# A change to a kernel

A Trainium2 kernel in Tile for eight cores. Each change is traced through the code before it is run; then its result is given, and at the end why.

## The inputs

From the reference program:

~~~python
D_MODEL = 1024
BATCH = 1
SEQ = 256
DEPTH = 2
GRID_W = 64
CTX_LEN = 256
MLA_HEADS = 8
QK_NOPE = 64
QK_ROPE = 32
V_DIM = 64
Q_LORA = 256
KV_LORA = 128
Q_BLOCK = 128
ROPE_BASE = 10000.0
ATTN_SCALE = (QK_NOPE + QK_ROPE) ** -0.5
ATTN_W = MLA_HEADS * V_DIM
POOL_WINDOWS = (2, 4, 8, 16)
POOL_GROUPS = 4
POOL_W = D_MODEL // 2
POOL_GC = POOL_W // POOL_GROUPS
IN_W = Q_LORA + KV_LORA + QK_ROPE + POOL_W
IN_SPLITS = (Q_LORA, Q_LORA + KV_LORA, Q_LORA + KV_LORA + QK_ROPE)
MIX_W = ATTN_W + POOL_W
FNET_GROUPS = 4
FNET_GC = D_MODEL // FNET_GROUPS
D_FF_DENSE = 2816
N_EXPERTS = 8
TOP_K = 2
D_FF_EXPERT = 3584
N_EVEN = (DEPTH + 1) // 2
N_ODD = DEPTH // 2
EPS = 1e-6
kernel_name = "hybrid_mla_pool_fnet_moe_prefix_dit"
_drawn_inputs = setup_float32
def setup_float32(seed: int = 0) -> dict:
    key = jax.random.key(0)
    ks = iter(jax.random.split(key, 32))
    D = D_MODEL
    HQ = MLA_HEADS * (QK_NOPE + QK_ROPE)
    HKV = MLA_HEADS * (QK_NOPE + V_DIM)
    def nrm(shape, scale):
        return jax.random.normal(next(ks), shape, jnp.float32) * scale
    return {
        "x": nrm((BATCH, SEQ, D), 1.0),
        "c": nrm((BATCH, D), 1.0),
        "ctx": nrm((BATCH, CTX_LEN, D), 1.0),
        "c_ctx": nrm((D,), 1.0),
        "ada_w": nrm((DEPTH, D, 6 * D), 0.5 * D ** -0.5),
        "ada_b": nrm((DEPTH, 6 * D), 0.02),
        "norm_mix_g": 1.0 + nrm((DEPTH, D), 0.02),
        "norm_ffn_g": 1.0 + nrm((DEPTH, D), 0.02),
        "mix_in_w": nrm((N_EVEN, D, IN_W), D ** -0.5),
        "cq_norm_g": 1.0 + nrm((N_EVEN, Q_LORA), 0.02),
        "ckv_norm_g": 1.0 + nrm((N_EVEN, KV_LORA), 0.02),
        "w_uq": nrm((N_EVEN, Q_LORA, HQ), Q_LORA ** -0.5),
        "w_ukv": nrm((N_EVEN, KV_LORA, HKV), KV_LORA ** -0.5),
        "pool_w": nrm((N_EVEN, POOL_GROUPS, POOL_GC, POOL_GC), POOL_GC ** -0.5),
        "pool_scale": 1.0 + nrm((N_EVEN, POOL_W), 0.02),
        "mix_out_w": nrm((N_EVEN, MIX_W, D), MIX_W ** -0.5),
        "ffn_w1": nrm((N_EVEN, D, D_FF_DENSE), D ** -0.5),
        "ffn_w3": nrm((N_EVEN, D, D_FF_DENSE), D ** -0.5),
        "ffn_w2": nrm((N_EVEN, D_FF_DENSE, D), D_FF_DENSE ** -0.5),
        "fnet_out_w": nrm((N_ODD, D, D), D ** -0.5),
        "router_w": nrm((N_ODD, D, N_EXPERTS), D ** -0.5),
        "moe_w1": nrm((N_ODD, N_EXPERTS, D, D_FF_EXPERT), D ** -0.5),
        "moe_w3": nrm((N_ODD, N_EXPERTS, D, D_FF_EXPERT), D ** -0.5),
        "moe_w2": nrm((N_ODD, N_EXPERTS, D_FF_EXPERT, D), D_FF_EXPERT ** -0.5),
        "final_g": 1.0 + nrm((D,), 0.02),
    }
def setup_float32(seed=0):
    import zlib
    import numpy as np
    out = dict(_drawn_inputs(seed))
    spreads = {}
    factors = {'ctx': 4.238,
     'norm_mix_g': 6.921,
     'norm_ffn_g': 4.216,
     'cq_norm_g': 8.0,
     'ckv_norm_g': 8.0,
     'pool_scale': 6.458,
     'final_g': 2.851}
    for name, (base, spread) in spreads.items():
        noise = np.random.default_rng([zlib.crc32(name.encode()), seed]).standard_normal(out[name].shape)
        drawn = base * np.exp(spread * noise) if base else spread * noise
        out[name] = __import__('jax').numpy.asarray(drawn.astype(out[name].dtype))
    for name, factor in factors.items():
        out[name] = (out[name] * factor).astype(out[name].dtype)
    return out
def setup_inputs():
    return {k: jnp.asarray(v).astype(jnp.bfloat16) for k, v in setup_float32(0).items()}
~~~

## The kernel

This version passes the check below. Parts that the changes do not touch are left out, as marked.

~~~python
import math
import ml_dtypes
import numpy as np
import concourse.bass as bass
from concourse import mybir
F32 = mybir.dt.float32
BF = mybir.dt.bfloat16
F16 = mybir.dt.float16
I32 = mybir.dt.int32
ACTF = mybir.ActivationFunctionType
ALU = mybir.AluOpType
ET = mybir.EngineType
AX = mybir.AxisListType
EPS = 1e-6
G = [list(range(8))]
ATTN_SCALE = 96 ** -0.5
# ... lines 17 to 22 stand in the diff
        "pool_scale": (None, ALL),
        "mix_out_w": (None, None, ALL),
        "ffn_w1": (None, None, ALL),
        "ffn_w3": (None, None, ALL),
        "ffn_w2": (None, ALL, None),
        "fnet_out_w": (None, None, ALL),
        "moe_w1": (None, ALL, None, None),
# ... lines 30 to 61 left out
def _consts_b():
    n = np.arange(256)
    C = np.cos(2 * np.pi * np.outer(n, n) / 256) / 16
    S = np.sin(2 * np.pi * np.outer(n, n) / 256) / 16
# ... lines 66 to 69 left out
def kernel(tc, ins, outs):
    nc = tc.nc
    V, A, PE, P, SP = nc.vector, nc.scalar, nc.tensor, nc.gpsimd, nc.sync
# ... lines 73 to 78 left out
    def after(inst, on):
        tc.add_manual_dep(
            inst.ins, on.ins.name,
            mybir.DependencyInfo(mybir.DependencyClass.Sync, mybir.DependencyReason.DATA),
            reason="order bulk loads behind the critical path",
        )
        return inst
    with tc.sbuf_pool(name="sb", bufs=1) as sb, \
# ... lines 87 to 89 left out
        def T(shape, dt, name):
            return sb.tile(shape, dt, name=name)
        def big(shape, dt, name):
            return sb.tile(shape, dt, name=name, tag="big", bufs=5)
        def e1k(shape, dt, name):
            return sb.tile(shape, dt, name=name, tag="e1k", bufs=8)
        def chunk(dt):
            return moe.tile([128, 6144], dt, name="chunk", tag="chunk")
        def carve(t, off, *dims):
            n = math.prod(dims)
            ap = t[:, off:off + n]
            if len(dims) > 1:
                names = "abcd"[:len(dims)]
                ap = ap.rearrange("p (%s) -> p %s" % (" ".join(names), " ".join(names)), **dict(zip(names, dims)))
            return ap
        def ps(shape, dt=F32):
            return pp.tile(shape, dt, name="ps", tag="ps", bufs=8)
        def exchange(dst, src, kind, pat, stream=None):
            with tc.collective(replica_groups=G, shared_outs=[dst], sems=1, stream=stream) as cc:
# ... lines 109 to 116 stand in the diff
        s2 = chunk(BF)
        wm = carve(s2, 0, 8, 576)
        s3 = chunk(F16)
        s4_ = chunk(BF)
        ar1 = carve(s4_, 0, 8, 768)
        s5 = chunk(BF)
        f1 = carve(s5, 0, 8, 352)
        f3 = carve(s5, 2816, 8, 352)
        s6 = chunk(BF)
        f2 = carve(s6, 0, 3, 1024)
        wo = carve(s6, 3072, 8, 128)
        wf = carve(s6, 4096, 8, 128)
        a3 = {}
        off3 = 0
        for nm, dims in (("pm", (2, 256)), ("krp", (4, 64)), ("vp", (4, 128)), ("p16", (2, 128)), ("ckr", (4, 128)),
                         ("mx", (256,)), ("ckT", (512,)), ("cqT", (2, 256)), ("krT", (512,)),
# ... lines 133 to 146 stand in the diff
                :, :, 0:2, bass.ds(pidS * 128, 128)],
        )
        mhalf = T([128, 8], F32, "mhalf")
        V.memset(mhalf[:], -0.5)
        wz = T([128, 512], BF, "wz")
        V.memset(wz[:], 0.0)
        rows = T([12, 128], BF, "rows")
        V.memset(rows[:], 1.0)
        dmy = T([128, 8], F32, "dmy")
# ... lines 156 to 167 stand in the diff
        SP.dma_start(out=wm[:, :, 0:416], in_=wmi[:, :, 0:416])
        id16 = ca[:, 0:128]
        qtab = ca[0:64, 128:384]
        ktab = ca[:, 384:512].rearrange("p (b c) -> p b c", b=2)
        selm = ca[0:12, 512:520].rearrange("p (v j) -> p v j", v=2)
        ones32 = T([128, 128], F32, "ones32")
# ... lines 174 to 188 stand in the diff
        V.scalar_tensor_tensor(s32[:], th[:], 1.0, cin[:], ALU.add, ALU.mult)
        s4 = T([128, 8, 4], BF, "s4")
# ... lines 191 to 224 stand in the diff
                PE.matmul(p_m0[:, v, :], lhsT=a0[:, k, v, :], rhs=s4[:, k, :], start=k == 0, stop=False)
            PE.matmul(p_m0[:, v, :], lhsT=rows[:], rhs=selm[:, v, :], start=False, stop=True)
        m0 = T([128, 2, 2], F32, "m0")
# ... lines 228 to 260 stand in the diff
        SP.dma_start(out=rwo[:], in_=ins["router_w"][0, bass.ds(pidS * 128, 128), :])
# ... lines 262 to 275 stand in the diff
        sv = wm[:, :, 384:448].rearrange("p k (d h s e) -> p k d h s e", d=2, h=2, s=2)
        for h in range(2):
            for s in range(2):
                V.tensor_copy(sv[:, :, 1, h, s, :], sv[:, :, 0, h, 1 - s, :])
        for b in range(2):
            for k in range(8):
                PE.matmul(p_kl[:, b, :], lhsT=hl[:, k, b * 128:(b + 1) * 128], rhs=wm[:, k, 256:448], start=k == 0, stop=k == 7)
# ... lines 283 to 286 left out
        ckr, krp = a3["ckr"], a3["krp"]
# ... lines 288 to 320 left out
        cqT = a3["cqT"]
        A.copy(cqT[:, 0, :], p_cq[:, 0, :])
        V.tensor_copy(cqT[:, 1, :], p_cq[:, 1, :])
        for b in range(2):
# ... lines 325 to 332 stand in the diff
        sqq = T([128, 2, 256], BF, "sqq")
        A.activation(sqq[:], p_cq[:], ACTF.Square, scale=1 / 16.0)
        for o in (0, 32):
            A.copy(krp[:, 2:4, o:o + 32], p_kc[:, :, 128:160])
# ... lines 337 to 412 left out
        for i in range(4):
            PE.matmul(p_f[:], lhsT=vp[:, i, :], rhs=pT[:, i, :], start=False, stop=i == 3)
        feat = a3["feat"]
        ev_f = V.tensor_scalar(feat, p_f[:], gT[:, 10:11], None, ALU.mult)
        V.tensor_reduce(mo0[:], p_mo[:], AX.X, ALU.add)
        feat_all = big([128, 8, 256], F16, "feat_all")
# ... lines 419 to 427 stand in the diff
        V.tensor_tensor(ot0[:], m0v, ohp[:].unsqueeze(1).broadcast_to([128, 4, 8]), ALU.mult)
        V.tensor_reduce(own0[:], ot0[:], AX.X, ALU.add)
        Af0 = T([128, 1], F32, "Af0")
        V.tensor_scalar(Af0[:], own0[:, 2:3], 1.0, gT[:, 4:5], ALU.add, ALU.mult)
        g2h = T([128, 1], F32, "g2h")
# ... lines 433 to 439 stand in the diff
                PE.matmul(p_[:, b:b + 1], lhsT=sq[:, b * 128:(b + 1) * 128], rhs=ones16[:, 0:1], start=True, stop=True)
            return A.copy(dst, p_[:])
        def rstd_from(tail):
            s_ = sb.tile([128, 2], F32, name="sr", bufs=4)
            V.tensor_reduce(s_[:], tail.rearrange("p r j -> p j r"), AX.X, ALU.add)
            m_ = sb.tile([128, 4], F32, name="ms", bufs=6)
            V.tensor_scalar(m_[:, 0:2], s_[:], 1 / 1024.0, EPS, ALU.mult, ALU.add)
            r_ = sb.tile([128, 4], F32, name="rs", bufs=6)
            P.tensor_tensor(r_[:, 0:2], m_[:, 0:2], mhalf[:, 0:2], ALU.pow)
            return r_
# ... lines 450 to 452 left out
        x1 = T([128, 256], F32, "x1")
        V.scalar_tensor_tensor(x1[:], p_o[:], own0[:, 0:1], xT[:], ALU.mult, ALU.add)
        sq1 = T([128, 256], BF, "sq1")
        A.activation(sq1[:], x1[:], ACTF.Square)
        pay1 = T([128, 260], BF, "pay1")
        V.tensor_scalar(pay1[:, 0:256], x1[:], Af0[:, 0:1], None, ALU.mult)
        ev_1 = sum_cols(sq1, pay1[:, 256:260].bitcast(F32))
        x1_all = big([128, 8, 260], BF, "x1_all")
        exchange(x1_all[:].bitcast(F32), pay1[:].bitcast(F32), "repeat", "R p f -> S p R f")
# ... lines 462 to 468 stand in the diff
        mw1 = ins["moe_w1"][0, 0].rearrange("(k p) f -> p k f", p=128)
        mw3 = ins["moe_w3"][0, 0].rearrange("(k p) f -> p k f", p=128)
        mw2 = ins["moe_w2"][0, 0].rearrange("(t p) c -> p t c", p=128)
# ... lines 472 to 478 stand in the diff
                w3s.append(carve(ch, 2048, 8, 256))
                w2s.append(carve(ch, 4096, 2, 1024))
            if w < 2:
                i_ = SP.dma_start(out=(w1s, w3s)[w][c], in_=(mw1, mw3)[w][:, :, c * 256:(c + 1) * 256])
            else:
                i_ = SP.dma_start(out=w2s[c], in_=mw2[:, c * 2:(c + 1) * 2, :])
# ... lines 485 to 493 stand in the diff
                n = 128 if t < 2 else 96
                for k in range(8):
                    PE.matmul(p_bias[0:n, w * 3 + t:w * 3 + t + 1], lhsT=src[:, k, t * 128:t * 128 + n], rhs=sh0[:, k:k + 1],
                              start=k == 0, stop=k == 7)
        bia = T([128, 10], F32, "bia")
        V.memset(bia[:], 0.0)
        for w in range(2):
# ... lines 501 to 562 stand in the diff
                PE.matmul(p_m1[:, i, :], lhsT=ar1[:, k, i * 128:(i + 1) * 128], rhs=s4[:, k, 0:2], start=k == 0, stop=False)
            PE.matmul(p_m1[:, i, 0:1], lhsT=abr[:], rhs=id16[0:18, 4 + i:5 + i], start=False, stop=True)
        p_g1 = ps([128, 8])
        PE.matmul(p_g1[:], lhsT=abr[:], rhs=id16[0:18, 10:18], start=True, stop=True)
        mo1 = T([128, 6], F32, "mo1")
        V.tensor_reduce(mo1[:], p_m1[:], AX.X, ALU.add)
        g1c = T([128, 8], F32, "g1c")
        V.tensor_copy(g1c[:], p_g1[:])
# ... lines 571 to 591 stand in the diff
        sh1 = T([128, 2, 4], F16, "sh1")
# ... lines 593 to 605 left out
        for gk in range(8):
            src = pws[gk // 2][:, gk % 2, :]
# ... lines 608 to 611 left out
        own1 = T([128, 6], F32, "own1")
        ot1 = T([128, 6, 8], F32, "ot1")
        V.tensor_tensor(ot1[:], m1v, ohp[:].unsqueeze(1).broadcast_to([128, 6, 8]), ALU.mult)
        V.tensor_reduce(own1[:], ot1[:], AX.X, ALU.add)
        Af2 = T([128, 1], F32, "Af2")
        V.tensor_scalar(Af2[:], own1[:, 4:5], 1.0, gT[:, 5:6], ALU.add, ALU.mult)
        p_sb = ps([128, 9])
        for m in range(2):
            for kk in range(2):
# ... lines 621 to 626 stand in the diff
            pY = ps([128, 256])
            for k in range(8):
                PE.matmul(pY[:], lhsT=x2_all[:, k, b * 128:(b + 1) * 128], rhs=wcs[:, k, :], start=k == 0, stop=k == 7)
# ... lines 630 to 636 left out
        fb = T([128, 1], F32, "fb")
        V.tensor_scalar(fb[:], p_fb[:], 16.0, own1[:, 2:3], ALU.mult, ALU.mult)
        p_n = ps([128, 256])
        for b in range(2):
# ... lines 641 to 666 stand in the diff
        V.tensor_copy(pay3[:, 0:256].rearrange("p (b c) -> p b c", b=2), p_xr[:])
        ev_3 = A.copy(p3f[:, 0:18], p_l3[:].rearrange("p b e -> p (b e)"))
# ... lines 669 to 678 stand in the diff
        lb9 = T([128, 9], F32, "lb9")
        lt = T([128, 3, 8], F32, "lt")
        V.tensor_copy(raw9[:, :, 0:8], lgv[:, :, 0:8])
        V.tensor_copy(lb9[:, 0:8], lgs[:, 18:26])
        V.tensor_tensor(lt[:, 0:2, :], lgv[:, :, 0:8], ohp[:].unsqueeze(1).broadcast_to([128, 2, 8]), ALU.mult)
        V.tensor_tensor(lt[:, 2, :], lgs[:, 18:26], ohp[:], ALU.mult)
# ... lines 685 to 688 left out
        for b in range(2):
            V.scalar_tensor_tensor(lg[:, b, :], raw9[:, b, :], r3[:, b:b + 1], lb9[:], ALU.mult, ALU.add)
        for b in range(2):
            V.max(mx8[:, b, :], lg[:, b, 0:8])
        lo = lg[:, :, 8]
# ... lines 694 to 702 stand in the diff
        p_pos = ps([128, 2])
        PE.matmul(p_pos[:], lhsT=upper, rhs=mine[:], start=True, stop=False)
        PE.matmul(p_pos[:, 1:2], lhsT=ones16[:], rhs=mine[:, 0:1], start=False, stop=True)
# ... lines 706 to 727 stand in the diff
        for k in range(8):
            pg = ps([128, 256])
            for b in range(2):
                PE.matmul(dyn(PE, pg[:]), lhsT=hr[:, b, k, :], rhs=dyn(PE, oh[:, b, :]), start=b == 0, stop=b == 1)
            if k % 2:
# ... lines 733 to 751 stand in the diff
            pu = p_us[f % NU]
            for w, src in enumerate((w1s[c], w3s[c])):
# ... lines 754 to 763 stand in the diff
            for s in range(2):
# ... lines 765 to 771 stand in the diff
            V.tensor_tensor(ge[:, :, 0], lo, mx8[:, :, 0], ALU.subtract)
            V.tensor_tensor(ge[:, :, 1], mx8[:, :, 1], mx8[:, :, 0], ALU.subtract)
            V.tensor_tensor(ge[:, :, 0], ge[:, :, 0], mine[:], ALU.mult)
            A.activation(ge[:, :, 0:2], ge[:, :, 0:2], ACTF.Exp)
            V.tensor_scalar(ge[:, :, 1], ge[:, :, 1], 1.0, 2.0, ALU.add, ALU.mult)
# ... lines 777 to 785 left out
        ogT = T([128, 2, 256], F16, "ogT")
        for f in range(NT):
# ... lines 788 to 790 left out
            if f == 4:
# ... lines 792 to 801 stand in the diff
            for j in range(2):
                d = d2 * 2 + j
                for s in range(2):
                    PE.matmul(py[:, j, :], lhsT=yt[:, s, d * 128:(d + 1) * 128], rhs=ogT[:, s, :], start=s == 0, stop=s == 1)
# ... lines 806 to 831 stand in the diff
~~~

## The check

Each version is built for the chip and then run in the instruction-level simulator with its race detector on. The run must end, and the outputs must be finite and agree with the reference within bounds. A version can fail by a data race, a semaphore race, a deadlock, NaN or inf, wrong values, a read of memory that it has not written, or a refusal by the build. The simulator fills memory that was never written with NaN and refuses most reads of bytes that still belong to an earlier tile. Tile gives a tile its slot at its first write; tiles of one tag take their slots in the order in which the code first writes them, while other ready work may be reordered; a deadlock over slots is found when the kernel is built.

## Change 1, to the kernel above

~~~diff
--- before.py
+++ after.py
@@ -17,6 +17,8 @@
 ALL = ("core_a", "core_b", "hbm")
 def input_shard_spec():
     return {
+        "x": (None, None, ALL),
+        "ctx": (None, None, ALL),
         "w_uq": (None, None, ALL),
         "w_ukv": (None, None, ALL),
         "pool_w": (None, ("core_a", "core_b"), None, "hbm"),
@@ -109,8 +111,6 @@
                 (sem,) = cc.sems
                 n = cc.remote_dma_broadcast_einops(dst, src, remote_sem=sem, **{kind: pat})
                 cc.wait_inc(sem, n, acquire=[dst])
-        xf = big([128, 2, 1024], BF, "xf")
-        cf = big([128, 2, 1024], BF, "cf")
         s1 = chunk(BF)
         a0 = carve(s1, 0, 8, 2, 128)
         ar0 = carve(s1, 2048, 8, 512)
@@ -133,14 +133,13 @@
                          ("qa", (256,)), ("qr", (256,)), ("feat", (256,)), ("dgk", (4, 128)), ("dgp", (2, 128))):
             a3[nm] = carve(s3, off3, *dims)
             off3 += math.prod(dims)
-        A.dma_start(out=xf[:], in_=ins["x"][0].rearrange("(b p) c -> p b c", p=128))
+        xo = T([128, 4, 128], BF, "xo")
+        A.dma_start(out=xo[:, 0:2, :], in_=ins["x"][0].rearrange("(b p) c -> p b c", p=128))
+        A.dma_start(out=xo[:, 2:4, :], in_=ins["ctx"][0].rearrange("(b p) c -> p b c", p=128))
         cin = T([128, 2, 8], BF, "cin")
         P.dma_start(out=cin[:, 0, :], in_=ins["c"][0].rearrange("(p k) -> p k", k=8))
         P.dma_start(out=cin[:, 1, :], in_=ins["c_ctx"].rearrange("(p k) -> p k", k=8))
         pidS = SP.partition_id()
-        pidP = P.partition_id()
-        pidV = V.partition_id()
-        pidT = PE.partition_id()
         SP.dma_start(
             out=a0,
             in_=ins["ada_w"][0].rearrange("(p k) (v c) -> p k v c", k=8, c=1024)[
@@ -156,12 +155,11 @@
         A.activation(dmy[:], mhalf[:], ACTF.Tanh)
         ca = T([128, 520], F16, "ca")
         A.dma_start(out=ca[:], in_=k16a[:])
-        P.dma_start(out=rows[0:2, :], in_=ins["ada_b"][0].rearrange("(v c) -> v c", c=1024)[0:2, bass.ds(pidP * 128, 128)])
-        P.dma_start(out=rows[2:4, :], in_=ins["norm_mix_g"][:, bass.ds(pidP * 128, 128)])
         A.dma_start(out=rows[7:9, :], in_=ins["cq_norm_g"][0].rearrange("(o c) -> o c", c=128))
         A.dma_start(out=rows[9:10, :], in_=ins["ckv_norm_g"][:, :])
         A.dma_start(out=rows[10:11, 64:128], in_=ins["pool_scale"][:, :])
-        A.dma_start(out=cf[:], in_=ins["ctx"][0].rearrange("(b p) c -> p b c", p=128))
+        SP.dma_start(out=rows[0:2, :], in_=ins["ada_b"][0].rearrange("(v c) -> v c", c=1024)[0:2, bass.ds(pidS * 128, 128)])
+        SP.dma_start(out=rows[2:4, :], in_=ins["norm_mix_g"][:, bass.ds(pidS * 128, 128)])
         SP.dma_start(out=rows[4:6, :], in_=ins["norm_ffn_g"][:, bass.ds(pidS * 128, 128)])
         SP.dma_start(out=rows[6:7, :], in_=ins["final_g"].rearrange("(o c) -> o c", o=1)[:, bass.ds(pidS * 128, 128)])
         wmi = ins["mix_in_w"][0].rearrange("(k p) c -> p k c", p=128)
@@ -174,15 +172,26 @@
         V.memset(ones32[:], 1.0)
         ones16 = T([128, 128], F16, "ones16")
         V.memset(ones16[:], 1.0)
-        wp = T([128, 128], BF, "wp")
-        V.memset(wp[:], 0.0)
-        vp = a3["vp"]
-        V.memset(vp, 0.0)
         def warm(n):
             t = ps([128, 512])
             for _ in range(n):
                 PE.matmul(t[:], lhsT=wz[:, 0:128], rhs=wz[:], start=True, stop=True)
-        warm(18)
+        warm(14)
+        junk = T([128, 512], BF, "junk")
+        junkv = T([128, 128], BF, "junkv")
+        def rstd(ss, n):
+            m_ = sb.tile([128, 4], F32, name="ms", bufs=6)
+            V.tensor_scalar(m_[:, 0:n], ss, EPS, None, ALU.add)
+            r_ = sb.tile([128, 4], F32, name="rs", bufs=6)
+            P.tensor_tensor(r_[:, 0:n], m_[:, 0:n], mhalf[:, 0:n], ALU.pow)
+            return r_
+        ss = T([128, 4], F32, "ss")
+        for b in (0, 2):
+            A.activation(junk[:, 0:128], xo[:, b, :], ACTF.Square, scale=1 / 32.0, accum_out=ss[:, b:b + 1])
+        for b in (1, 3):
+            V.tensor_tensor_reduce(junkv[:], xo[:, b, :], xo[:, b, :], 1 / 1024.0, 0.0, ALU.mult, ALU.add, ss[:, b:b + 1])
+        ssa = T([128, 8, 4], F32, "ssa")
+        exchange(ssa[:], ss[:], "repeat", "R p f -> S p R f", stream="mods")
         th = T([128, 2, 8], F32, "th")
         A.activation(th[:], cin[:], ACTF.Tanh, scale=0.5)
         s32 = T([128, 2, 8], F32, "s32")
@@ -191,34 +200,18 @@
         s4v = s4[:].rearrange("p k (j h) -> p j k h", h=2)
         V.tensor_scalar(s4v[:, :, :, 0], s32[:], 0.5, None, ALU.mult)
         V.scalar_tensor_tensor(s4v[:, :, :, 1], s32[:], 0.5, s4v[:, :, :, 0], ALU.mult, ALU.subtract)
-        junk = T([128, 1024], BF, "junk")
-        junkv = T([128, 1024], BF, "junkv")
-        def rstd(ss, n):
-            m_ = sb.tile([128, 4], F32, name="ms", bufs=6)
-            V.tensor_scalar(m_[:, 0:n], ss, EPS, None, ALU.add)
-            r_ = sb.tile([128, 4], F32, name="rs", bufs=6)
-            P.tensor_tensor(r_[:, 0:n], m_[:, 0:n], mhalf[:, 0:n], ALU.pow)
-            return r_
-        def token_norm(src, name):
-            ss = T([128, 2], F32, name)
-            A.activation(junk[:], src[:, 0, :], ACTF.Square, scale=1 / 32.0, accum_out=ss[:, 0:1])
-            V.tensor_tensor_reduce(junkv[:], src[:, 1, :], src[:, 1, :], 1 / 1024.0, 0.0, ALU.mult, ALU.add, ss[:, 1:2])
-            return rstd(ss[:], 2)
-        def norm_T(src, r, name):
-            xh = T([128, 2, 128], F16, name)
-            for b in range(2):
-                V.tensor_scalar(xh[:, b, :], src[:, b, bass.ds(pidV * 128, 128)], r[:, b:b + 1], None, ALU.mult)
-            p_ = ps([128, 256], F16)
-            for b in range(2):
-                PE.transpose(p_[:, b * 128:(b + 1) * 128], xh[:, b, :], id16)
-            return p_
-        rl = token_norm(xf, "ssl")
+        sst = T([128, 4], F32, "sst")
+        V.tensor_reduce(sst[:], ssa[:].rearrange("p r j -> p j r"), AX.X, ALU.add)
+        rx = rstd(sst[:], 4)
         p_rows = ps([128, 12])
         PE.matmul(p_rows[:], lhsT=rows[:], rhs=id16[0:12, 0:12], start=True, stop=True)
         gT = T([128, 12], F32, "gT")
         V.tensor_copy(gT[:], p_rows[:])
-        p_tl = norm_T(xf, rl, "xhl")
-        warm(2)
+        p_x = ps([128, 256])
+        for b in range(2):
+            PE.matmul(p_x[:, b * 128:(b + 1) * 128], lhsT=xo[:, b, :], rhs=id16, start=True, stop=True)
+        xT = T([128, 256], F32, "xT")
+        A.copy(xT[:], p_x[:])
         p_m0 = ps([128, 2, 4])
         for v in range(2):
             for k in range(8):
@@ -228,33 +221,47 @@
         V.tensor_reduce(m0[:], p_m0[:].rearrange("p v (j h) -> p v j h", h=2), AX.X, ALU.add)
         A0 = T([128, 2], F32, "A0")
         V.tensor_scalar(A0[:], m0[:, 1, :], gT[:, 2:3], None, ALU.mult)
+        warm(4)
+        xh = T([128, 4, 128], F16, "xh")
+        p_t0 = ps([128, 4, 128], F16)
+        for b in range(4):
+            V.tensor_scalar(xh[:, b, :], xo[:, b, :], rx[:, b:b + 1], None, ALU.mult)
+            PE.transpose(p_t0[:, b, :], xh[:, b, :], id16)
         hol = T([128, 256], F16, "hol")
-        ev_a = V.tensor_scalar(hol[:], p_tl[:], A0[:, 0:1], m0[:, 0, 0:1], ALU.mult, ALU.add)
+        hoc = T([128, 256], F16, "hoc")
         hl = big([128, 8, 256], F16, "hl")
         hc = big([128, 8, 256], F16, "hc")
-        hoc = T([128, 256], F16, "hoc")
+        ev_a = V.tensor_scalar(hol[:], p_t0[:, 0:2, :].rearrange("p b c -> p (b c)"), A0[:, 0:1], m0[:, 0, 0:1], ALU.mult, ALU.add)
+        ev_b = A.activation(hoc[:], p_t0[:, 2:4, :].rearrange("p b c -> p (b c)"), ACTF.Identity, scale=A0[:, 1:2], bias=m0[:, 0, 1:2])
         with tc.collective(replica_groups=G, shared_outs=[hl[:], hc[:]], sems=2) as cc:
             n1 = cc.remote_dma_broadcast_einops(hl[:], hol[:], remote_sem=cc.sems[0], repeat="R p f -> S p R f")
-            rc = token_norm(cf, "ssc")
-            p_tc = norm_T(cf, rc, "xhc")
-            ev_b = A.activation(hoc[:], p_tc[:], ACTF.Identity, scale=A0[:, 1:2], bias=m0[:, 0, 1:2])
             n2 = cc.remote_dma_broadcast_einops(hc[:], hoc[:], remote_sem=cc.sems[1], repeat="R p f -> S p R f")
             cc.wait_inc(cc.sems[0], n1, acquire=[hl[:]])
             cc.wait_inc(cc.sems[1], n2, acquire=[hc[:]])
+        wp = T([128, 128], BF, "wp")
+        V.memset(wp[:], 0.0)
+        vp = a3["vp"]
+        V.memset(vp, 0.0)
+        id32 = T([128, 128], F32, "id32")
+        V.tensor_copy(id32[:], id16)
+        zt = T([128, 4, 256], BF, "zt")
+        NU = 3
+        tnh = T([128, NU, 256], F32, "tnh")
+        V.memset(tnh[:], -1.0)
         wq = T([128, 2, 96], BF, "wq")
-        after(SP.dma_start(out=wq[:], in_=ins["w_uq"][0].rearrange("(k p) c -> p k c", p=128)), ev_a)
+        after(SP.dma_start(out=wq[:], in_=ins["w_uq"][0].rearrange("(k p) c -> p k c", p=128)), ev_b)
         wkv = T([128, 128], BF, "wkv")
         SP.dma_start(out=wkv[:], in_=ins["w_ukv"][0])
-        after(SP.dma_start(out=wm[:, :, 448:576], in_=wmi[:, :, bass.ds((pidS // 2) * 128 + 416, 128)]), ev_b)
+        SP.dma_start(out=wm[:, :, 448:576], in_=wmi[:, :, bass.ds((pidS // 2) * 128 + 416, 128)])
         pm = a3["pm"]
         SP.dma_start(out=pm, in_=kpool[bass.ds(pidS, 1)].rearrange("o p b t -> (o p) b t"))
-        adw = ins["ada_w"].rearrange("l (p k) c -> l p k c", k=8)
-        SP.dma_start(out=ar0, in_=adw[0][:, :, bass.ds(pidS * 512 + 2048, 512)])
+        SP.dma_start(out=wp[:, 64:128], in_=ins["pool_w"][0, 0])
         abr = T([18, 128], BF, "abr")
         SP.dma_start(out=abr[0:4, :], in_=ins["ada_b"][0, bass.ds(pidS * 512 + 2048, 512)].rearrange("(k c) -> k c", c=128))
         SP.dma_start(out=abr[4:10, :], in_=ins["ada_b"][1, bass.ds(pidS * 768, 768)].rearrange("(k c) -> k c", c=128))
         SP.dma_start(out=abr[10:18, :], in_=ins["norm_mix_g"][1].rearrange("(k c) -> k c", c=128))
-        SP.dma_start(out=wp[:, 64:128], in_=ins["pool_w"][0, 0])
+        adw = ins["ada_w"].rearrange("l (p k) c -> l p k c", k=8)
+        SP.dma_start(out=ar0, in_=adw[0][:, :, bass.ds(pidS * 512 + 2048, 512)])
         ohp = T([128, 8], F32, "ohp")
         SP.dma_start(out=ohp[:], in_=koh[bass.ds(pidS, 1)].rearrange("o p e -> (o p) e"))
         rwo = T([128, 8], BF, "rwo")
@@ -262,14 +269,9 @@
         SP.dma_start(out=wo[0:64], in_=ins["mix_out_w"][0, 0:512].rearrange("(r p) c -> p r c", p=64))
         SP.dma_start(out=wo[64:128], in_=ins["mix_out_w"][0, 512:1024].rearrange("(r p) c -> p r c", p=64))
         SP.dma_start(out=f1, in_=ins["ffn_w1"][0].rearrange("(k p) c -> p k c", p=128))
-        p_x = ps([128, 256])
-        for b in range(2):
-            PE.matmul(p_x[:, b * 128:(b + 1) * 128], lhsT=xf[:, b, bass.ds(pidT * 128, 128)], rhs=id16, start=True, stop=True)
-        xT = T([128, 256], F32, "xT")
-        A.copy(xT[:], p_x[:])
-        id32 = T([128, 128], F32, "id32")
-        V.tensor_copy(id32[:], id16)
-        warm(8)
+        SP.dma_start(out=f3, in_=ins["ffn_w3"][0].rearrange("(k p) c -> p k c", p=128))
+        SP.dma_start(out=f2[:, 0:2, :], in_=ins["ffn_w2"][0, 0:256].rearrange("(k p) c -> p k c", p=128))
+        warm(7)
         p_kl = ps([128, 2, 192])
         p_kc = ps([128, 2, 160])
         p_cq = ps([128, 2, 256])
@@ -325,8 +327,8 @@
             V.tensor_scalar(dgk[:, b, :], id16, rkl[:, b:b + 1], None, ALU.mult)
         for b in range(2):
             A.activation(junk[:, 0:128], p_kc[:, b, 0:128], ACTF.Square, scale=128 ** -0.5, accum_out=skc[:, b:b + 1])
+        V.tensor_copy(ckr[:, 2:4, :], p_kc[:, :, 0:128])
         rkc = rstd(skc[:], 2)
-        V.tensor_copy(ckr[:, 2:4, :], p_kc[:, :, 0:128])
         wqk = T([128, 2, 128], F16, "wqk")
         for hf in range(2):
             V.tensor_scalar(wqk[:, hf, :], p_wk[:, hf, :], gT[:, 7 + hf:8 + hf], None, ALU.mult)
@@ -419,9 +421,8 @@
         exchange(feat_all[:], feat, "repeat", "R p f -> S p R f")
         md0 = T([128, 8, 4], F32, "md0")
         exchange(md0[:], mo0[:], "repeat", "R p f -> S p R f", stream="mods")
-        after(SP.dma_start(out=f3, in_=ins["ffn_w3"][0].rearrange("(k p) c -> p k c", p=128)), ev_f)
-        SP.dma_start(out=f2[:, 0:2, :], in_=ins["ffn_w2"][0, 0:256].rearrange("(k p) c -> p k c", p=128))
-        SP.dma_start(out=f2[0:96, 2, :], in_=ins["ffn_w2"][0, 256:352])
+        after(SP.dma_start(out=f2[0:96, 2, :], in_=ins["ffn_w2"][0, 256:352]), ev_f)
+        SP.dma_start(out=ar1, in_=adw[1][:, :, bass.ds(pidS * 768, 768)])
         m0v = md0[:].rearrange("p r i -> p (r i)").rearrange("p (v k) -> p v k", k=8)
         own0 = T([128, 4], F32, "own0")
         ot0 = T([128, 4, 8], F32, "ot0")
@@ -433,7 +434,7 @@
         V.tensor_scalar(g2h[:], own0[:, 3:4], 0.5, None, ALU.mult)
         sh0 = T([128, 8], F16, "sh0")
         V.tensor_copy(sh0[:], m0v[:, 1, :])
-        warm(10)
+        warm(6)
         def sum_cols(sq, dst):
             p_ = ps([128, 2])
             for b in range(2):
@@ -462,7 +463,6 @@
         cb = T([128, 1408], F16, "cb")
         after(SP.dma_start(out=cb[:], in_=k16b[:]), ev_1)
         SP.dma_start(out=wf, in_=ins["fnet_out_w"][0].rearrange("(k p) c -> p k c", p=128))
-        SP.dma_start(out=ar1, in_=adw[1][:, :, bass.ds(pidS * 768, 768)])
         cs = cb[:, 0:1024].rearrange("p (k c) -> p k c", k=2)
         iota = cb[:, 1024:1280]
         upper = cb[:, 1280:1408]
@@ -472,7 +472,7 @@
         NC, NT = 14, 28
         w1s, w3s, w2s = [], [], []
         def expert_load(j, on=None):
-            c, w = divmod(j, 3)
+            c, w = divmod(j, 3) if j < 36 else ((12, 0), (12, 1), (13, 0), (13, 1), (12, 2), (13, 2))[j - 36]
             if w == 0:
                 ch = chunk(BF)
                 w1s.append(carve(ch, 0, 8, 256))
@@ -485,9 +485,12 @@
             if on is not None:
                 after(i_, on)
         nj = 0
-        for _ in range(2):
-            expert_load(nj)
-            nj += 1
+        def load_pieces(n, on=None):
+            nonlocal nj
+            for i in range(n):
+                expert_load(nj, on if i == 0 else None)
+                nj += 1
+        load_pieces(5)
         p_bias = ps([128, 6])
         for w, src in enumerate((f1, f3)):
             for t in range(3):
@@ -501,62 +504,6 @@
             V.tensor_copy(bia[:, w * 3:w * 3 + 2], p_bias[:, w * 3:w * 3 + 2])
             V.tensor_copy(bia[0:96, w * 3 + 2:w * 3 + 3], p_bias[0:96, w * 3 + 2:w * 3 + 3])
         V.tensor_scalar(bia[:, 7:10], bia[:, 0:3], 0.5, None, ALU.mult)
-        warm(5)
-        r1 = rstd_from(x1_all[:, :, 256:260].bitcast(F32))
-        dg = e1k([128, 2, 128], F32, "dg")
-        for b in range(2):
-            V.tensor_scalar(dg[:, b, :], id32[:], r1[:, b:b + 1], None, ALU.mult)
-        pus = [ps([128, 2, 256]) for _ in range(3)]
-        def ffn_up(t, w):
-            n = 128 if t < 2 else 96
-            for k in range(8):
-                PE.matmul(pus[t][0:n, w, :], lhsT=(f1, f3)[w][:, k, t * 128:t * 128 + n], rhs=x1_all[:, k, 0:256], start=k == 0, stop=k == 7)
-        ffn_up(0, 0)
-        ffn_up(0, 1)
-        p_rb = ps([128, 256])
-        for b in range(2):
-            PE.matmul(p_rb[:, b * 128:(b + 1) * 128], lhsT=ones32[:], rhs=dg[:, b, :], start=True, stop=True)
-        rB = e1k([128, 256], F32, "rB")
-        A.copy(rB[:], p_rb[:])
-        ffn_up(1, 0)
-        ffn_up(2, 0)
-        ffn_up(1, 1)
-        ffn_up(2, 1)
-        z = T([128, 3, 256], BF, "z")
-        v2 = []
-        u1s = []
-        tts = []
-        for t in range(3):
-            n = 128 if t < 2 else 96
-            u1 = e1k([128, 256], F32, "u1")
-            qq = e1k([128, 256], F32, "qq")
-            V.tensor_tensor(u1[0:n], pus[t][0:n, 0, :], rB[0:n], ALU.mult)
-            A.activation(qq[0:n], u1[0:n], ACTF.Tanh, scale=0.5, bias=bia[0:n, 7 + t:8 + t])
-            A.activation(u1[0:n], u1[0:n], ACTF.Identity, bias=bia[0:n, t:t + 1])
-            u1s.append(u1)
-            tts.append(qq)
-        for t in range(3):
-            n = 128 if t < 2 else 96
-            u3 = e1k([128, 256], F32, "u3")
-            V.scalar_tensor_tensor(u1s[t][0:n], tts[t][0:n], 1.0, u1s[t][0:n], ALU.add, ALU.mult)
-            V.tensor_tensor(u3[0:n], pus[t][0:n, 1, :], rB[0:n], ALU.mult)
-            V.scalar_tensor_tensor(z[0:n, t, :], u3[0:n], bia[0:n, 3 + t:4 + t], u1s[t][0:n], ALU.add, ALU.mult)
-        y_own = big([128, 8, 256], BF, "y_own")
-        pys = [ps([128, 2, 256]) for _ in range(4)]
-        for t in range(2):
-            for d in range(8):
-                PE.matmul(pys[d // 2][:, d % 2, :], lhsT=f2[:, t, d * 128:(d + 1) * 128], rhs=z[:, t, :],
-                          start=t == 0 and d % 2 == 0, stop=False)
-        for d in range(8):
-            PE.matmul(pys[d // 2][:, d % 2, :], lhsT=f2[0:96, 2, d * 128:(d + 1) * 128], rhs=z[0:96, 2, :],
-                      start=False, stop=d % 2 == 1)
-        for d2 in range(4):
-            ev_y = (V.tensor_copy if d2 % 2 == 0 else A.copy)(y_own[:, d2 * 2:d2 * 2 + 2, :], pys[d2][:])
-        y_in = big([128, 8, 256], BF, "y_in")
-        exchange(y_in[:], y_own[:], "rearrange", "R p S f -> S p R f")
-        for j in range(2):
-            expert_load(nj, ev_y if j == 0 else None)
-            nj += 1
         p_m1 = ps([128, 6, 2])
         for i in range(6):
             for k in range(8):
@@ -571,21 +518,66 @@
         md1 = T([128, 8, 6], F32, "md1")
         exchange(md1[:], mo1[:], "repeat", "R p f -> S p R f", stream="mods")
         warm(4)
-        p_y = ps([128, 256])
-        for r in range(8):
-            PE.matmul(p_y[:], lhsT=id16, rhs=y_in[:, r, :], start=r == 0, stop=r == 7)
-        x2 = T([128, 256], F32, "x2")
-        V.scalar_tensor_tensor(x2[:], p_y[:], g2h[:, 0:1], x1[:], ALU.mult, ALU.add)
-        sq2 = T([128, 256], BF, "sq2")
-        A.activation(sq2[:], x2[:], ACTF.Square)
-        pay2 = T([128, 260], BF, "pay2")
-        V.tensor_copy(pay2[:, 0:256], x2[:])
-        ev_2 = sum_cols(sq2, pay2[:, 256:260].bitcast(F32))
-        x2_all = big([128, 8, 260], BF, "x2_all")
-        exchange(x2_all[:].bitcast(F32), pay2[:].bitcast(F32), "repeat", "R p f -> S p R f")
-        for j in range(4):
-            expert_load(nj, ev_2 if j == 0 else None)
-            nj += 1
+        r1 = rstd_from(x1_all[:, :, 256:260].bitcast(F32))
+        dg = e1k([128, 2, 128], F32, "dg")
+        for b in range(2):
+            V.tensor_scalar(dg[:, b, :], id32[:], r1[:, b:b + 1], None, ALU.mult)
+        pus = [ps([128, 2, 256]) for _ in range(3)]
+        def ffn_up(t, w):
+            n = 128 if t < 2 else 96
+            for k in range(8):
+                PE.matmul(pus[t][0:n, w, :], lhsT=(f1, f3)[w][:, k, t * 128:t * 128 + n], rhs=x1_all[:, k, 0:256], start=k == 0, stop=k == 7)
+        ffn_up(0, 0)
+        ffn_up(0, 1)
+        p_rb = ps([128, 256])
+        for b in range(2):
+            PE.matmul(p_rb[:, b * 128:(b + 1) * 128], lhsT=ones32[:], rhs=dg[:, b, :], start=True, stop=True)
+        rB = e1k([128, 256], F32, "rB")
+        A.copy(rB[:], p_rb[:])
+        ffn_up(1, 0)
+        ffn_up(2, 0)
+        ffn_up(1, 1)
+        ffn_up(2, 1)
+        z = T([128, 3, 256], BF, "z")
+        def ffn_a(t):
+            n = 128 if t < 2 else 96
+            u1 = e1k([128, 256], F32, "u1")
+            qq = e1k([128, 256], F32, "qq")
+            V.tensor_tensor(u1[0:n], pus[t][0:n, 0, :], rB[0:n], ALU.mult)
+            A.activation(qq[0:n], u1[0:n], ACTF.Tanh, scale=0.5, bias=bia[0:n, 7 + t:8 + t])
+            A.activation(u1[0:n], u1[0:n], ACTF.Identity, bias=bia[0:n, t:t + 1])
+            return u1, qq
+        def ffn_b(t, u1, qq):
+            n = 128 if t < 2 else 96
+            V.scalar_tensor_tensor(u1[0:n], qq[0:n], 1.0, u1[0:n], ALU.add, ALU.mult)
+        def ffn_c(t, u1):
+            n = 128 if t < 2 else 96
+            u3 = e1k([128, 256], F32, "u3")
+            V.tensor_tensor(u3[0:n], pus[t][0:n, 1, :], rB[0:n], ALU.mult)
+            V.scalar_tensor_tensor(z[0:n, t, :], u3[0:n], bia[0:n, 3 + t:4 + t], u1[0:n], ALU.add, ALU.mult)
+        ua0 = ffn_a(0)
+        ua1 = ffn_a(1)
+        ffn_b(0, *ua0)
+        ffn_c(0, ua0[0])
+        ua2 = ffn_a(2)
+        ffn_b(1, *ua1)
+        ffn_c(1, ua1[0])
+        ffn_b(2, *ua2)
+        ffn_c(2, ua2[0])
+        y_own = big([128, 8, 256], BF, "y_own")
+        pys = [ps([128, 2, 256]) for _ in range(4)]
+        for t in range(2):
+            for d in range(8):
+                PE.matmul(pys[d // 2][:, d % 2, :], lhsT=f2[:, t, d * 128:(d + 1) * 128], rhs=z[:, t, :],
+                          start=t == 0 and d % 2 == 0, stop=False)
+        for d in range(8):
+            PE.matmul(pys[d // 2][:, d % 2, :], lhsT=f2[0:96, 2, d * 128:(d + 1) * 128], rhs=z[0:96, 2, :],
+                      start=False, stop=d % 2 == 1)
+        for d2 in range(4):
+            ev_y = (V.tensor_copy if d2 % 2 == 0 else A.copy)(y_own[:, d2 * 2:d2 * 2 + 2, :], pys[d2][:])
+        y_in = big([128, 8, 256], BF, "y_in")
+        exchange(y_in[:], y_own[:], "rearrange", "R p S f -> S p R f")
+        load_pieces(3, ev_y)
         m1v = md1[:].rearrange("p r i -> p (r i)").rearrange("p (v k) -> p v k", k=8)
         A1 = T([128, 8], F32, "A1")
         V.scalar_tensor_tensor(A1[:], m1v[:, 1, :], 1.0, g1c[:], ALU.add, ALU.mult)
@@ -621,6 +613,38 @@
                 PE.matmul(p_sb[:, m * 4:m * 4 + 4], lhsT=cs[:, kk, m * 128:(m + 1) * 128], rhs=sh1[:, kk, :], start=kk == 0, stop=kk == 1)
         sbt = T([128, 2, 4], F16, "sbt")
         V.tensor_copy(sbt[:].rearrange("p m g -> p (m g)"), p_sb[:, 0:8])
+        warm(2)
+        p_y = ps([128, 256])
+        for r in range(8):
+            PE.matmul(p_y[:], lhsT=id16, rhs=y_in[:, r, :], start=r == 0, stop=r == 7)
+        x2 = T([128, 256], F32, "x2")
+        V.scalar_tensor_tensor(x2[:], p_y[:], g2h[:, 0:1], x1[:], ALU.mult, ALU.add)
+        sq2 = T([128, 256], BF, "sq2")
+        A.activation(sq2[:], x2[:], ACTF.Square)
+        pay2 = T([128, 260], BF, "pay2")
+        V.tensor_copy(pay2[:, 0:256], x2[:])
+        ev_2 = sum_cols(sq2, pay2[:, 256:260].bitcast(F32))
+        warm(7)
+        x2_all = big([128, 8, 260], BF, "x2_all")
+        exchange(x2_all[:].bitcast(F32), pay2[:].bitcast(F32), "repeat", "R p f -> S p R f")
+        load_pieces(5, ev_2)
+        rw32 = T([128, 8], F32, "rw32")
+        V.tensor_copy(rw32[:], rwo[:])
+        shB = e1k([128, 128], F32, "shB")
+        V.tensor_scalar(shB[:], ones32[:], own1[:, 3:4], None, ALU.mult)
+        pay3 = T([128, 308], BF, "pay3")
+        p3f = pay3[:, 256:308].bitcast(F32)
+        p_lb = ps([128, 8])
+        PE.matmul(p_lb[:], lhsT=shB[:], rhs=rw32[:], start=True, stop=True)
+        A.copy(p3f[:, 18:26], p_lb[:])
+        dgf = e1k([128, 2, 128], F32, "dgf")
+        V.tensor_scalar(dgf[:, 0, :], id32[:], gT[:, 6:7], None, ALU.mult)
+        p_fg = ps([128, 128])
+        PE.matmul(p_fg[:], lhsT=ones32[:], rhs=dgf[:, 0, :], start=True, stop=True)
+        fgB = T([128, 128], F32, "fgB")
+        A.copy(fgB[:], p_fg[:])
+        dgg = T([128, 128], F16, "dgg")
+        V.tensor_scalar(dgg[:], id16, own1[:, 5:6], None, ALU.mult)
         r2 = rstd_from(x2_all[:, :, 256:260].bitcast(F32))
         Y = T([128, 2, 256], F16, "Y")
         for b in range(2):
@@ -641,26 +665,19 @@
             for t in range(2):
                 PE.matmul(p_n[:], lhsT=Y[:, b, t * 128:(t + 1) * 128], rhs=cs[:, b, t * 256:(t + 1) * 256],
                           start=b == 0 and t == 0, stop=b == 1 and t == 1)
-        rw32 = T([128, 8], F32, "rw32")
-        V.tensor_copy(rw32[:], rwo[:])
-        shB = e1k([128, 128], F32, "shB")
-        V.tensor_scalar(shB[:], ones32[:], own1[:, 3:4], None, ALU.mult)
-        pay3 = T([128, 308], BF, "pay3")
-        p3f = pay3[:, 256:308].bitcast(F32)
-        p_lb = ps([128, 8])
-        PE.matmul(p_lb[:], lhsT=shB[:], rhs=rw32[:], start=True, stop=True)
-        A.copy(p3f[:, 18:26], p_lb[:])
+        V.tensor_tensor(x2[:, 0:1], x2[:, 0:1], fb[:], ALU.add)
         x3 = T([128, 256], F32, "x3")
         V.scalar_tensor_tensor(x3[:], p_n[:], own1[:, 2:3], x2[:], ALU.mult, ALU.add)
-        V.tensor_tensor(x3[:, 0:1], x3[:, 0:1], fb[:], ALU.add)
+        x3b = T([128, 256], BF, "x3b")
+        A.activation(x3b[:], x3[:], ACTF.Copy, scale=Af2[:, 0:1])
+        x3a = e1k([128, 256], F32, "x3a")
+        V.tensor_scalar(x3a[:], x3[:], Af2[:, 0:1], None, ALU.mult)
         sq3 = T([128, 256], BF, "sq3")
         A.activation(sq3[:], x3[:], ACTF.Square)
-        x3a = e1k([128, 256], F32, "x3a")
-        V.tensor_scalar(x3a[:], x3[:], Af2[:, 0:1], None, ALU.mult)
         p_xr = ps([128, 2, 128])
         p_l3 = ps([128, 2, 9])
         for b in range(2):
-            PE.matmul(p_xr[:, b, :], lhsT=x3a[:, b * 128:(b + 1) * 128], rhs=id32[:], start=True, stop=True)
+            PE.matmul(p_xr[:, b, :], lhsT=x3b[:, b * 128:(b + 1) * 128], rhs=id16, start=True, stop=True)
         for b in range(2):
             PE.matmul(p_l3[:, b, 0:8], lhsT=x3a[:, b * 128:(b + 1) * 128], rhs=rw32[:], start=True, stop=True)
             PE.matmul(p_l3[:, b, 8:9], lhsT=sq3[:, b * 128:(b + 1) * 128], rhs=ones16[:, 0:1], start=True, stop=True)
@@ -669,10 +686,12 @@
         x3_all = big([128, 8, 308], BF, "x3_all")
         exchange(x3_all[:].bitcast(F32), pay3[:].bitcast(F32), "repeat", "R p f -> S p R f")
         lgs = T([128, 26], F32, "lgs")
-        V.tensor_reduce(lgs[:], x3_all[:, :, 256:308].bitcast(F32).rearrange("p r j -> p j r"), AX.X, ALU.add)
+        x3f = x3_all[:, :, 256:308].bitcast(F32).rearrange("p r j -> p j r")
+        ms3 = T([128, 2], F32, "ms3")
+        V.tensor_reduce(ms3[:], x3f[:, 8:18:9, :], AX.X, ALU.add)
+        V.tensor_scalar(ms3[:], ms3[:], 1 / 1024.0, EPS, ALU.mult, ALU.add)
+        V.tensor_reduce(lgs[:], x3f, AX.X, ALU.add)
         lgv = lgs[:, 0:18].rearrange("p (b e) -> p b e", b=2)
-        ms3 = T([128, 2], F32, "ms3")
-        V.tensor_scalar(ms3[:], lgv[:, :, 8], 1 / 1024.0, EPS, ALU.mult, ALU.add)
         r3 = T([128, 2], F32, "r3")
         P.tensor_tensor(r3[:], ms3[:], mhalf[:, 0:2], ALU.pow)
         raw9 = T([128, 2, 9], F32, "raw9")
@@ -694,9 +713,9 @@
         mine = T([128, 2], F16, "mine")
         V.tensor_tensor(mine[:], lo, mx8[:, :, 1], ALU.is_ge)
         hr = big([128, 2, 8, 128], F16, "hr")
-        for b in range(2):
-            A.activation(hr[:, b], x3_all[:, :, b * 128:(b + 1) * 128], ACTF.Copy, scale=r3[:, b:b + 1])
-        warm(14)
+        A.activation(hr[:, 0], x3_all[:, :, 0:128], ACTF.Copy, scale=r3[:, 0:1])
+        V.tensor_scalar(hr[:, 1], x3_all[:, :, 128:256], r3[:, 1:2], None, ALU.mult)
+        warm(12)
         p_ct = ps([128, 1])
         for b in range(2):
             PE.matmul(p_ct[:], lhsT=ones16[:], rhs=mine[:, b:b + 1], start=b == 0, stop=b == 1)
@@ -706,22 +725,19 @@
         cnt = T([128, 2], I32, "cnt")
         big_ = T([128, 1], F32, "big_")
         V.tensor_scalar(cnt[:, 0:1], p_ct[:], 32.0, None, ALU.max)
-        V.tensor_scalar(big_[:], p_ct[:], 128.0, 480.0, ALU.is_gt, ALU.mult)
-        V.tensor_scalar(cnt[:, 1:2], big_[:], 32.0, None, ALU.add)
         posm = T([128, 2], F32, "posm")
         V.scalar_tensor_tensor(posm[:], mine[:], -1000.0, p_pos[:], ALU.mult, ALU.add)
         oh = T([128, 2, 256], BF, "oh")
         for b in range(2):
             V.tensor_scalar(oh[:, b, :], iota, posm[:, b:b + 1], None, ALU.is_equal)
         nreg = nc.values_load(cnt[0:1, 0:1], engines=[ET.PE, ET.Activation, ET.DVE], min_val=32, max_val=256)
-        nreg2 = nc.values_load(cnt[0:1, 1:2], engines=[ET.PE], min_val=32, max_val=512)
+        V.tensor_scalar(big_[:], p_ct[:], 128.0, 480.0, ALU.is_gt, ALU.mult)
+        V.tensor_scalar(cnt[:, 1:2], big_[:], 32.0, None, ALU.add)
         shp = {}
         for eng in (PE, A, V):
             r_ = eng.shape_register(0)
             eng.move_shape([r_], [[(1, nreg)]])
             shp[eng] = r_
-        shp2 = PE.shape_register(1)
-        PE.move_shape([shp2], [[(1, nreg2)]])
         def dyn(eng, ap):
             return ap.shape_from_register(shp[eng])
         xg = big([128, 8, 256], BF, "xg")
@@ -733,19 +749,19 @@
                 A.activation(dyn(A, xg[:, k, :]), dyn(A, pg[:]), ACTF.Identity, bias=m1v[:, 3, k:k + 1])
             else:
                 V.tensor_scalar(dyn(V, xg[:, k, :]), dyn(V, pg[:]), m1v[:, 3, k:k + 1], None, ALU.add)
-        while nj < 3 * NC:
-            expert_load(nj, ev_3 if nj == 8 else None)
-            nj += 1
-        NU = 3
+        load_pieces(3 * NC - nj, ev_3)
+        nreg2 = nc.values_load(cnt[0:1, 1:2], engines=[ET.PE, ET.Activation, ET.DVE], min_val=32, max_val=512)
+        shp2 = {}
+        for eng in (PE, A, V):
+            r_ = eng.shape_register(1)
+            eng.move_shape([r_], [[(1, nreg2)]])
+            shp2[eng] = r_
         p_og = ps([128, 2, 256], F16)
         p_us = [ps([128, 2, 256]) for _ in range(NU)]
         p_ys = [ps([128, 512]) for _ in range(4)]
-        tnh = T([128, NU, 256], F32, "tnh")
-        V.memset(tnh[:], 0.0)
-        for pu in p_us:
-            V.memset(pu[:], 0.0)
-        for py in p_ys[2:]:
-            V.memset(py[:], 0.0)
+        mmt = T([128, NU, 256], F32, "mmt")
+        yt = big([128, 2, 1024], F16, "yt")
+        V.memset(yt[:, 1, :], 0.0)
         zs = {}
         def up(f):
             c, i = divmod(f, 2)
@@ -754,10 +770,9 @@
                 for k in range(8):
                     PE.matmul(dyn(PE, pu[:, w, :]), lhsT=src[:, k, i * 128:(i + 1) * 128], rhs=dyn(PE, xg[:, k, :]), start=k == 0, stop=k == 7)
             A.activation(dyn(A, tnh[:, f % NU, :]), dyn(A, pu[:, 0, :]), ACTF.Tanh, scale=0.5)
-            mm_ = e1k([128, 256], F32, "mm_")
-            V.scalar_tensor_tensor(mm_[:], tnh[:, f % NU, :], 1.0, pu[:, 0, :], ALU.add, ALU.mult)
-            z_ = sb.tile([128, 256], BF, name="z_", bufs=4)
-            V.tensor_tensor(z_[:], mm_[:], pu[:, 1, :], ALU.mult)
+            th_, mm_, z_ = tnh[:, f % NU, :], mmt[:, f % NU, :], zt[:, f % 4, :]
+            V.scalar_tensor_tensor(mm_, th_, 1.0, pu[:, 0, :], ALU.add, ALU.mult)
+            V.tensor_tensor(z_, mm_, pu[:, 1, :], ALU.mult)
             zs[f] = z_
         def down(f):
             c, i = divmod(f, 2)
@@ -765,7 +780,7 @@
                 for h in range(2):
                     o, w = p_ys[s * 2 + h][:], w2s[c][:, i, h * 512:(h + 1) * 512]
                     if s:
-                        o, w = o.shape_from_register(shp2), w.shape_from_register(shp2)
+                        o, w = o.shape_from_register(shp2[PE]), w.shape_from_register(shp2[PE])
                     PE.matmul(o, lhsT=zs[f][:, s * 128:(s + 1) * 128], rhs=w, start=f == 0, stop=f == NT - 1)
         def gates():
             ge = T([128, 2, 4], F32, "ge")
@@ -792,10 +807,10 @@
                 gates()
         down(NT - 2)
         down(NT - 1)
-        yt = big([128, 2, 1024], F16, "yt")
-        for s in range(2):
-            for h in range(2):
-                (V.tensor_copy if h == 0 else A.copy)(yt[:, s, h * 512:(h + 1) * 512], p_ys[s * 2 + h][:])
+        V.tensor_copy(yt[:, 0, 0:512], p_ys[0][:])
+        A.copy(yt[:, 0, 512:1024], p_ys[1][:])
+        V.tensor_scalar(yt[:, 1, 0:512].shape_from_register(shp2[V]), p_ys[2][:].shape_from_register(shp2[V]), 1.0, None, ALU.mult)
+        A.activation(yt[:, 1, 512:1024].shape_from_register(shp2[A]), p_ys[3][:].shape_from_register(shp2[A]), ACTF.Copy)
         yo2 = big([128, 8, 256], BF, "yo2")
         for d2 in range(4):
             py = ps([128, 2, 256])
@@ -806,26 +821,27 @@
             (V.tensor_copy if d2 % 2 == 0 else A.copy)(yo2[:, d2 * 2:d2 * 2 + 2, :], py[:])
         yi2 = big([128, 8, 256], BF, "yi2")
         exchange(yi2[:], yo2[:], "rearrange", "R p S f -> S p R f")
-        warm(10)
-        p_z = ps([128, 256])
-        for r in range(8):
-            PE.matmul(p_z[:], lhsT=id16, rhs=yi2[:, r, :], start=r == 0, stop=r == 7)
-        x4 = T([128, 256], F32, "x4")
-        V.scalar_tensor_tensor(x4[:], p_z[:], own1[:, 5:6], x3[:], ALU.mult, ALU.add)
-        sq4 = T([128, 256], BF, "sq4")
-        A.activation(sq4[:], x4[:], ACTF.Square)
-        x4g = T([128, 256], F16, "x4g")
-        V.tensor_scalar(x4g[:], x4[:], gT[:, 6:7], None, ALU.mult)
-        p_r4 = ps([128, 256], F16)
-        for b in range(2):
-            PE.transpose(p_r4[:, b * 128:(b + 1) * 128], x4g[:, b * 128:(b + 1) * 128], id16)
+        x3h = T([128, 256], BF, "x3h")
+        x3l = T([128, 256], BF, "x3l")
+        V.tensor_copy(x3h[:], x3[:])
+        V.tensor_tensor(x3l[:], x3[:], x3h[:], ALU.subtract)
+        warm(7)
         pay4 = T([128, 260], BF, "pay4")
-        sum_cols(sq4, pay4[:, 256:260].bitcast(F32))
-        V.tensor_copy(pay4[:, 0:256], p_r4[:])
+        p4f = pay4[:, 256:260].bitcast(F32)
+        p_ts = [ps([128, 128]) for _ in range(2)]
+        for b in range(2):
+            for i, xp in enumerate((x3h, x3l)):
+                PE.matmul(p_ts[b][:], lhsT=xp[:, b * 128:(b + 1) * 128], rhs=id16, start=i == 0, stop=False)
+        for b in range(2):
+            for r in range(8):
+                PE.matmul(p_ts[b][:], lhsT=yi2[:, r, b * 128:(b + 1) * 128], rhs=dgg[:], start=False, stop=r == 7)
+        for b in range(2):
+            A.activation(junk[:, 0:128], p_ts[b][:], ACTF.Square, accum_out=p4f[:, b:b + 1])
+            V.tensor_tensor(pay4[:, b * 128:(b + 1) * 128], p_ts[b][:], fgB[:], ALU.mult)
         x4_all = big([128, 8, 260], BF, "x4_all")
         exchange(x4_all[:].bitcast(F32), pay4[:].bitcast(F32), "repeat", "R p f -> S p R f")
         r4 = rstd_from(x4_all[:, :, 256:260].bitcast(F32))
         ob = big([128, 2, 8, 128], BF, "ob")
-        V.tensor_scalar(ob[:, 0], x4_all[:, :, 0:128], r4[:, 0:1], None, ALU.mult)
-        A.activation(ob[:, 1], x4_all[:, :, 128:256], ACTF.Copy, scale=r4[:, 1:2])
-        SP.dma_start(out=outs[0][0].rearrange("(b p) c -> p b c", p=128), in_=ob[:].rearrange("p b r c -> p b (r c)"))
+        for b in range(2):
+            V.tensor_scalar(ob[:, b], x4_all[:, :, b * 128:(b + 1) * 128], r4[:, b:b + 1], None, ALU.mult)
+            (SP, A)[b].dma_start(out=outs[0][0, b * 128:(b + 1) * 128, :], in_=ob[:, b].rearrange("p r c -> p (r c)"))
~~~

### Trace

1. Hunks, in order.
- Specs: `x`, `ctx` become column shards. `xf`, `cf` (tag `big`) give way to `xo` [128,4,128].
- `rows` loads move to SP; `pidP`, `pidV`, `pidT` go.
- Squares go to `ss`, a new exchange on stream "mods" fills `ssa`, then `sst`, `rx`. `p_x`, `xT` move up.
- `p_t0` [128,4,128] F16 replaces two transpose tiles. `wp`, `vp`, `id32` move; `zt`, `tnh` appear, `tnh` set to -1.0.
- SP loads reorder; `ckr` copy swaps; `ar1`, `f3`, `f2` load earlier; the `expert_load` order changes at j = 36.
- Dense FFN is split into `ffn_a/b/c` (tag `e1k`); the `p_m1` block moves ahead of it.
- `p_y`, `x2` move; `fgB`, `dgg` appear; `fb` is added into `x2`; `x3b` feeds `p_xr`; `ms3` comes from a strided reduce; `hr` is split over two engines.
- `nreg2` goes to three engines; memsets of `p_us`, `p_ys[2:]` go; `yt` is allocated early with half 1 zeroed; `mmt` and `zt` replace per-step tiles.
- `p_ts` computes the final sum token-major; output leaves in two DMAs.

2. Front: does the norm still cover 1024 columns? Each core squares its 128 columns at 1/1024 (`scale=1 / 32.0`, squared; or `1 / 1024.0`). `ssa` [128,8,4] is summed over r by `"p r j -> p j r"`. Eight partial sums of 128 make the mean over 1024. `ss` columns 0,2 come from ScalarE, 1,3 from VectorE, so all four are written before the exchange. `rx[:, b]` scales `xo[:, b]` with x in 0:2, ctx in 2:4; `hol` takes 0:2 and `hoc` 2:4. The values agree.

3. `p_t0`: four F16 transposes of 128 columns give 1024 bytes, one bank. The PSUM page says a 2-byte transpose overwrites whatever its flag, and each run is even and aligned. `ev_a` on VectorE and `ev_b` on ScalarE read one tile; the tile framework orders two engines on one bank. Nothing open.

4. `rows` is memset to 1.0 and then rows 0:2, 2:4 are loaded from SP with `pidS`; the consumer `p_rows` reads `rows` after all its writers. `junk` is cut to 512 columns, and every printed use takes 0:128. Uses in omitted lines cannot be judged.

5. `big`, five slots: hl, hc, prb, pT, feat_all fill them; x1_all and y_own come next. Then y_in, x2_all, x3_all, hr, xg, yt follow in that order. At `V.memset(yt[:, 1, :], 0.0)`, y_in's last reader is `p_y`, issued long before, so a slot is free. yo2, yi2, x4_all, ob reuse x2_all, x3_all, hr, xg, each finished by then. No wait points backwards.

6. `e1k`, eight slots: dg, rB, u1_0, qq_0, u1_1, qq_1, u3_0, u1_2 fill them. qq_2 is ninth and can take dg, read only by `p_rb`. Does u3_1, tenth, land on rB, which it also reads? Slots come from a free pool; by then qq_0 and u1_0 have ended with `ffn_c(0, ua0[0])`, so rB's slot is not needed.

7. Expert pieces: 5 + 3 + 5 = 13, then `3 * NC - nj` = 29, total 42. The tail is (12,0), (12,1), (13,0), (13,1), (12,2), (13,2); each w == 0 comes before the other pieces of its chunk, and the appends run c = 0..13. `w2s[12]` exists when (12,2) arrives. The chunk count of the pool is in omitted lines.

8. Logits: columns 8 and 17 hold the squared sums; `8:18:9` selects 8 and 17. `x2[:, 0:1]` gains `fb` after `pay2` copied it, so `x3` column 0 is unchanged in value.

9. Second half of the tokens: `p_ys[2]`, `p_ys[3]` lose their memset. With at most 128 tokens, nreg2 = 32, so `PE.matmul` writes 32 columns; `yt[:, 1, ...]` evacuation uses the same register value on VectorE and ScalarE, and reads 32. The rest of `yt[:, 1, :]` is the memset zero. With more, nreg2 = 512 covers all. These reads stay inside the writes.

10. Is the same true of `p_us`? In `up(f)`, `PE.matmul(dyn(PE, pu[:, w, :]), ...)` writes nreg columns of each half, nreg = max(count, 32). 256 tokens times two choices over eight experts average 64 per core. Take 64: pu[:, 0, 0:64] and pu[:, 1, 0:64] are written; columns 64..255 of both halves are not.

11. The next lines read full width: `V.scalar_tensor_tensor(mm_, th_, 1.0, pu[:, 0, :], ALU.add, ALU.mult)` and `V.tensor_tensor(z_, mm_, pu[:, 1, :], ALU.mult)`, 256 columns each, with no `dyn`. Before the change, `for pu in p_us: V.memset(pu[:], 0.0)` wrote them. That loop is deleted, and no other printed write covers pu columns 64..255.

12. Does `V.memset(tnh[:], -1.0)` make the read harmless? Arithmetically it is meant to: tanh + 1 = 0 there, and zero times a finite leftover is 0. The operand is still fetched. f = 0 uses p_us[0], f = 1 p_us[1], f = 2 p_us[2], each for the first time; f = 3 returns to p_us[0] with the same 64 columns written; f = 27 uses p_us[0] likewise. The tail never gets a write.

13. Whose bytes are they? Tag `ps` has eight slots, and `p_og`, three `p_us` and four `p_ys` fill all eight after `pg`, `p_pos`, `warm` tiles and earlier ones. So p_us[0]'s bank held an earlier tile's data, for example a `warm` tile [128,512], and the unwritten tail of 192 columns per half still belongs to it. The check refuses such a read; a byte never written would be NaN, also caught. The only rescue is all eight cores having 256 tokens on their expert, which top-2 routing cannot give: eight cores would need 2048 picks out of 512.

14. Remaining: `mmt`, `zt` are fully written before `down` reads 128-column slices. In `p_ts`, `x3h`, `x3l` then `yi2` with `dgg` accumulate in each tile, one bank apiece; ScalarE and VectorE reads of it are ordered by the framework. `fgB` is written by `A.copy` well before. Nothing there precedes step 11.

15. Weighing: the front, pools and final sum close. The full-width read of a partly written `pu` at f = 0 is certain on every schedule and on at least most cores, and comes before the zero factor can matter. Forecast: the simulator will refuse the read of `pu` in the first `scalar_tensor_tensor` of the expert loop.

Verdict before the run: it reads memory that it has not written, or goes out of bounds (chance of passing: 10 in 100).

### Result

The version read memory that it had not written, or went out of bounds.

~~~text
concourse.bass_interp.WorkerFailure: Worker process crashed during simulation: 1 (exit code 1), 2 (exit code 1), 3 (exit code 1), 4 (exit code 1), 5 (exit code 1), 6 (exit code 1), 7 (exit code 1), 8 (exit code 1)
Worker 1 raised RuntimeError: Attempt to read data for psum tensor ps_1208 (id: 70) accessed memory that's potentially conflicting with
- ps_808 (line 108, id: 37)
(The other workers' errors are in this exception's `raised`, and on stderr.)
~~~

## Trying a fix

Steps 10 to 13 found this fault: `ps_1208` is the `pu` read full width in `up(f)`, and `ps_808` is the earlier `ps` tile still holding its tail. The deleted `V.memset(pu[:], 0.0)` must return.

~~~diff
--- before.py
+++ after.py
@@ -760,4 +760,6 @@
         p_us = [ps([128, 2, 256]) for _ in range(NU)]
         p_ys = [ps([128, 512]) for _ in range(4)]
+        for pu in p_us:
+            V.memset(pu[:], 0.0)
         mmt = T([128, NU, 256], F32, "mmt")
         yt = big([128, 2, 1024], F16, "yt")
~~~

Each of the three `p_us` banks is fully written before the first full-width read, and the tail then gives (-1 + 1) * 0 = 0. The loop stood there in the passing version, so slot order is known: three `p_us`, four `p_ys` and `p_og` make eight. `p_ys[2:]` needs no memset, as the `shp2` reads match the writes. The open risk is a later fault in the register-shaped evacuation into `yt` or in `p_ts`. Chance of passing: 84 in 100.

The patched version passed the check.

The run confirms that writing the three `p_us` tiles in full is enough, and that nothing behind them fails the check; the patched version was not run on a chip. The message names `ps_1208` and not `pu`; that the restored loop alone ends the refusal shows that it is one of the `p_us` tiles. The patch cures the fault and gives up the removal of three PSUM memsets. "must return" is too strong: `dyn` widths on both reads, with `zt` zeroed once, would also keep unwritten `pu` columns unread, though no run tested that. `p_ys[2:]` needs no mending.

## Why change 1 failed

The deciding rule is that the simulator refuses most reads of bytes that still belong to an earlier tile, this one included; it comes from the stated check. The passing kernel also read `pu` full width. Its `V.memset(pu[:], 0.0)`, one full write per tile before the first matmul, gave every tail column to the new tile. Later uses of the same `p_us` tile keep those zeros, because `nreg` does not change.

On a chip (not run) likely only the checker objects: `V.memset(tnh[:], -1.0)` makes the first factor 0, so a finite leftover gives 0 in `mm_` and `z_`. The printed `ps` tiles are F32 or F16, and a finite F16 in the high half of a word is never an fp32 inf or NaN. Non-finite leftovers would break this; the PSUM page says that data persists across kernels.

The trace in hindsight. The forecast was right. Steps 10 to 13 decided it, and they hold: partial `dyn` write, full-width read, deleted memset. Recounted: 512 picks over eight experts give 64; one `p_og`, three `p_us` and four `p_ys` make eight slots; pieces 5 + 3 + 5 = 13, and 29 left of 42. Step 13 offered a `warm` tile as an example of the earlier owner; the message does not say which call made that tile. Step 4 left the unprinted uses of `junk`, and step 7 the chunk count, to omitted lines. The first result settles that the zero factor does not satisfy the check. The patched version passed with the front, the pools, the `shp2` evacuation into `yt` and the final sum unchanged, so none of them hid a second fault that the check finds.

To carry over. When a full write of a tile is removed and the writes that remain cover only part of it, such as a register-set width, compare that part with every read; a zero multiplier on the tail does not make the read legal for the checker.
